# K-cache scoring phase rebuilt around four key-transpose buffers, half of them in the weight staging buffer, with the following projection phase and its weight loads reordered

A Trainium2 kernel in raw Bass, reviewed for correctness before it was run.

## The reference

~~~python
import jax, jax.numpy as jnp
from jax import lax
import numpy as np
D_MODEL = 2048
BATCH = 1
SEQ = 256
DEPTH = 2
DEC_BATCH = 8
DEC_SEQ = 4
PAST_LEN = 1024
PAGE_SIZE = 128
D_A = D_MODEL // 2
A_GROUPS = 8
A_CHUNK = 128
B_HEADS = 8
B_HEAD_DIM = (D_MODEL // 2) // B_HEADS
D_B = B_HEADS * B_HEAD_DIM
MOBA_BLOCK = 256
MOBA_TOPK = 3
Q_BLOCK = 128
D_C = D_MODEL
CONV_W = 31
N_AB = (DEPTH + 1) // 2
N_CONV = DEPTH // 2
EPS = 1e-6
NEG = -1e30
kernel_name = 'hybrid_chunkmlp_moba_conformer_decode_step'
def rmsnorm(x, g):
    xf = x.astype(jnp.float32)
    r = lax.rsqrt(jnp.mean(xf * xf, axis=-1, keepdims=True) + EPS)
    return (xf * r).astype(x.dtype) * g
def layernorm(x, g, b):
    xf = x.astype(jnp.float32)
    mu = jnp.mean(xf, axis=-1, keepdims=True)
    var = jnp.mean(jnp.square(xf - mu), axis=-1, keepdims=True)
    return ((xf - mu) * lax.rsqrt(var + EPS)).astype(x.dtype) * g + b
def adaln_mod(c, w, b):
    m = jax.nn.silu(c) @ w + b
    return jnp.split(m[:, None, :], 3, axis=-1)
def alibi_slopes():
    return jnp.asarray(np.array([2.0 ** (-8.0 * (h + 1) / B_HEADS) for h in range(B_HEADS)], np.float32))
def chunk_mix(u, v, ws, bs):
    bn, L, _ = u.shape
    n = min(L, A_CHUNK)
    nc = L // n
    w = ws[:, :n, :n] * jnp.tril(jnp.ones((n, n), ws.dtype))
    vr = v.reshape(bn, nc, n, A_GROUPS, D_A // A_GROUPS)
    mix = jnp.einsum('gts,bcsgd->bctgd', w, vr) + bs[:, :n].T[None, None, :, :, None]
    return u * mix.reshape(bn, L, D_A)
def moba_attend(q, kb, vb, t, slopes):
    H, NB = kb.shape[0], kb.shape[1]
    qf = q * (B_HEAD_DIM ** -0.5)
    kbar = jnp.mean(kb.astype(jnp.float32), axis=2)
    j = t // MOBA_BLOCK
    g = jnp.einsum('hqd,hnd->hqn', qf.astype(jnp.float32), kbar)
    past = jnp.arange(NB)[None, None, :] < j[None, :, None]
    g = jnp.where(past, g, NEG)
    _, top = lax.top_k(g, min(MOBA_TOPK, NB))
    top_valid = top < j[None, :, None]
    own = jnp.broadcast_to(j[None, :, None], (H, q.shape[1], 1)).astype(top.dtype)
    sel = jnp.concatenate([top, own], axis=-1)
    valid = jnp.concatenate([top_valid, jnp.ones(own.shape, bool)], axis=-1)
    hidx = jnp.arange(H)[:, None, None]
    ks = kb[hidx, sel]
    vs = vb[hidx, sel]
    pos = sel[..., None] * MOBA_BLOCK + jnp.arange(MOBA_BLOCK)
    dist = (t[None, :, None, None] - pos).astype(jnp.float32)
    s = jnp.einsum('hqd,hqnkd->hqnk', qf, ks).astype(jnp.float32) - slopes[:, None, None, None] * dist
    s = jnp.where(valid[..., None] & (dist >= 0), s, NEG)
    p = jax.nn.softmax(s.reshape(H, q.shape[1], -1), axis=-1).reshape(s.shape)
    return jnp.einsum('hqnk,hqnkd->hqd', p.astype(vs.dtype), vs)
def pad_to_block(x, axis):
    L = x.shape[axis]
    Lp = -(-L // MOBA_BLOCK) * MOBA_BLOCK
    pads = [(0, 0)] * x.ndim
    pads[axis] = (0, Lp - L)
    return jnp.pad(x, pads)
def moba_prompt(q, k, v, slopes):
    bn, S = q.shape[0], q.shape[1]
    kp, vp = pad_to_block(k, 1), pad_to_block(v, 1)
    nb = kp.shape[1] // MOBA_BLOCK
    kb = kp.reshape(bn, nb, MOBA_BLOCK, B_HEADS, B_HEAD_DIM).transpose(0, 3, 1, 2, 4)
    vb = vp.reshape(bn, nb, MOBA_BLOCK, B_HEADS, B_HEAD_DIM).transpose(0, 3, 1, 2, 4)
    nq = S // Q_BLOCK
    qb = q.reshape(bn, nq, Q_BLOCK, B_HEADS, B_HEAD_DIM).transpose(0, 1, 3, 2, 4)
    tq = jnp.arange(S, dtype=jnp.int32).reshape(nq, Q_BLOCK)
    def per_seq(args):
        qs, kbs, vbs = args
        return lax.map(lambda a: moba_attend(a[0], kbs, vbs, a[1], slopes), (qs, tq))
    out = lax.map(per_seq, (qb, kb, vb))
    return out.transpose(0, 1, 3, 2, 4).reshape(bn, S, D_B)
def moba_sample(q, k, v, cache_k, cache_v, page_table, slopes):
    db, ds = q.shape[0], q.shape[1]
    past = page_table.shape[1] * cache_k.shape[1]
    tq = past + jnp.arange(ds, dtype=jnp.int32)
    def per_seq(args):
        qs, kn, vn, pt = args
        kall = pad_to_block(jnp.concatenate([cache_k[pt].reshape(past, B_HEADS, B_HEAD_DIM), kn], axis=0), 0)
        vall = pad_to_block(jnp.concatenate([cache_v[pt].reshape(past, B_HEADS, B_HEAD_DIM), vn], axis=0), 0)
        nb = kall.shape[0] // MOBA_BLOCK
        kb = kall.reshape(nb, MOBA_BLOCK, B_HEADS, B_HEAD_DIM).transpose(2, 0, 1, 3)
        vb = vall.reshape(nb, MOBA_BLOCK, B_HEADS, B_HEAD_DIM).transpose(2, 0, 1, 3)
        return moba_attend(qs.transpose(1, 0, 2), kb, vb, tq, slopes)
    out = lax.map(per_seq, (q, k, v, page_table))
    return out.transpose(0, 2, 1, 3).reshape(db, ds, D_B)
def ab_project(h, w_in, ln_g, ln_b, ws, bs):
    widths = [D_A, D_A, D_A, D_B, D_B, D_B, D_B]
    idx = [int(i) for i in np.cumsum(widths)[:-1]]
    u_a, v_a, z_a, q_b, k_b, v_b, z_b = jnp.split(h @ w_in, idx, axis=-1)
    bn, L = h.shape[0], h.shape[1]
    vn = layernorm(jax.nn.gelu(v_a), ln_g, ln_b)
    y_a = chunk_mix(jax.nn.gelu(u_a), vn, ws, bs) * jax.nn.silu(z_a)
    shp = (bn, L, B_HEADS, B_HEAD_DIM)
    return y_a, q_b.reshape(shp), k_b.reshape(shp), v_b.reshape(shp), z_b, vn
def conv_mixer(h, w_in, conv_w, conv_b, ln_g, ln_b, w_out, prev):
    a, b, z = jnp.split(h @ w_in, 3, axis=-1)
    glu = a * jax.nn.sigmoid(b)
    full = jnp.concatenate([prev.astype(glu.dtype), glu], axis=1)
    y = lax.conv_general_dilated(full, conv_w[:, None, :].astype(full.dtype), window_strides=(1,), padding='VALID',
                                 dimension_numbers=('NWC', 'WIO', 'NWC'), feature_group_count=D_C) + conv_b
    y = jax.nn.silu(layernorm(y, ln_g, ln_b)) * jax.nn.silu(z)
    return y @ w_out, full[:, -(CONV_W - 1):]
def setup_inputs(seed: int = 0) -> dict:
    key = jax.random.key(seed)
    ks = jax.random.split(key, 32)
    f = jnp.float32
    n_pages = PAST_LEN // PAGE_SIZE
    n_phys = (DEC_BATCH * n_pages * 5) // 4
    nrm = lambda k, s, sc: jax.random.normal(k, s, f) * sc
    d_ab_in = 3 * D_A + 4 * D_B
    perm = jax.random.permutation(ks[5], n_phys)[:DEC_BATCH * n_pages]
    return {
        'x_prompt': nrm(ks[0], (BATCH, SEQ, D_MODEL), 1.0),
        'x_sample': nrm(ks[1], (DEC_BATCH, DEC_SEQ, D_MODEL), 1.0),
        'cache_b_k': nrm(ks[2], (N_AB, n_phys, PAGE_SIZE, B_HEADS, B_HEAD_DIM), 1.0),
        'cache_b_v': nrm(ks[3], (N_AB, n_phys, PAGE_SIZE, B_HEADS, B_HEAD_DIM), 1.0),
        'state_c_conv': nrm(ks[4], (N_CONV, DEC_BATCH, CONV_W - 1, D_C), 0.5),
        'page_table': perm.reshape(DEC_BATCH, n_pages).astype(jnp.int32),
        'c_prompt': nrm(ks[6], (BATCH, D_MODEL), 1.0),
        'c_sample': nrm(ks[7], (DEC_BATCH, D_MODEL), 1.0),
        'ada_w': nrm(ks[8], (DEPTH, D_MODEL, 3 * D_MODEL), 0.5 * D_MODEL ** -0.5),
        'ada_b': nrm(ks[9], (DEPTH, 3 * D_MODEL), 0.01),
        'norm_g': 1.0 + nrm(ks[10], (DEPTH, D_MODEL), 0.05),
        'ab_w_in': nrm(ks[11], (N_AB, D_MODEL, d_ab_in), D_MODEL ** -0.5),
        'a_ln_g': 1.0 + nrm(ks[12], (N_AB, D_A), 0.05),
        'a_ln_b': nrm(ks[13], (N_AB, D_A), 0.05),
        'a_ws': nrm(ks[14], (N_AB, A_GROUPS, A_CHUNK, A_CHUNK), A_CHUNK ** -0.5),
        'a_bs': 1.0 + nrm(ks[15], (N_AB, A_GROUPS, A_CHUNK), 0.1),
        'ab_w_out': nrm(ks[16], (N_AB, D_A + D_B, D_MODEL), (D_A + D_B) ** -0.5),
        'c_w_in': nrm(ks[17], (N_CONV, D_MODEL, 3 * D_C), D_MODEL ** -0.5),
        'c_conv_w': nrm(ks[18], (N_CONV, CONV_W, D_C), CONV_W ** -0.5),
        'c_conv_b': nrm(ks[19], (N_CONV, D_C), 0.01),
        'c_ln_g': 1.0 + nrm(ks[20], (N_CONV, D_C), 0.05),
        'c_ln_b': nrm(ks[21], (N_CONV, D_C), 0.05),
        'c_w_out': nrm(ks[22], (N_CONV, D_C, D_MODEL), D_C ** -0.5),
        'final_norm_g': 1.0 + nrm(ks[23], (D_MODEL,), 0.05),
    }
def reference(x_prompt, x_sample, cache_b_k, cache_b_v, state_c_conv, page_table, c_prompt, c_sample,
              ada_w, ada_b, norm_g, ab_w_in, a_ln_g, a_ln_b, a_ws, a_bs, ab_w_out,
              c_w_in, c_conv_w, c_conv_b, c_ln_g, c_ln_b, c_w_out, final_norm_g):
    slopes = alibi_slopes()
    xp, xs = x_prompt, x_sample
    k_p, v_p, k_s, v_s, av_s, cv_p, cv_s = [], [], [], [], [], [], []
    for layer in range(DEPTH):
        shp, scp, gtp = adaln_mod(c_prompt, ada_w[layer], ada_b[layer])
        shs, scs, gts = adaln_mod(c_sample, ada_w[layer], ada_b[layer])
        hp = rmsnorm(xp, norm_g[layer]) * (1.0 + scp) + shp
        hs = rmsnorm(xs, norm_g[layer]) * (1.0 + scs) + shs
        i = layer // 2
        if layer % 2 == 0:
            ya_p, qp, kp, vp, zp, _ = ab_project(hp, ab_w_in[i], a_ln_g[i], a_ln_b[i], a_ws[i], a_bs[i])
            ya_s, qs, kn, vn, zs, vas = ab_project(hs, ab_w_in[i], a_ln_g[i], a_ln_b[i], a_ws[i], a_bs[i])
            yb_p = moba_prompt(qp, kp, vp, slopes) * jax.nn.silu(zp)
            yb_s = moba_sample(qs, kn, vn, cache_b_k[i], cache_b_v[i], page_table, slopes) * jax.nn.silu(zs)
            yp = jnp.concatenate([ya_p, yb_p], axis=-1) @ ab_w_out[i]
            ys = jnp.concatenate([ya_s, yb_s], axis=-1) @ ab_w_out[i]
            k_p.append(kp); v_p.append(vp); k_s.append(kn); v_s.append(vn); av_s.append(vas)
        else:
            zero_prev = jnp.zeros((xp.shape[0], CONV_W - 1, D_C), hp.dtype)
            yp, sp = conv_mixer(hp, c_w_in[i], c_conv_w[i], c_conv_b[i], c_ln_g[i], c_ln_b[i], c_w_out[i], zero_prev)
            ys, ss = conv_mixer(hs, c_w_in[i], c_conv_w[i], c_conv_b[i], c_ln_g[i], c_ln_b[i], c_w_out[i], state_c_conv[i])
            cv_p.append(sp); cv_s.append(ss)
        xp = xp + gtp * yp
        xs = xs + gts * ys
    y_prompt = rmsnorm(xp, final_norm_g)
    y_sample = rmsnorm(xs, final_norm_g)
    return (y_prompt, y_sample, jnp.stack(k_p), jnp.stack(v_p), jnp.stack(k_s), jnp.stack(v_s),
            jnp.stack(av_s), jnp.stack(cv_p), jnp.stack(cv_s))
_drawn_inputs = setup_inputs
def setup_inputs(seed=0):
    import zlib
    import numpy as np
    out = dict(_drawn_inputs(seed))
    spreads = {}
    factors = {'ada_b': 3.653, 'a_bs': 5.728, 'c_conv_b': 8.0, 'c_ln_g': 8.0, 'c_ln_b': 8.0}
    for name, (base, spread) in spreads.items():
        noise = np.random.default_rng([zlib.crc32(name.encode()), seed]).standard_normal(out[name].shape)
        drawn = base * np.exp(spread * noise) if base else spread * noise
        out[name] = __import__('jax').numpy.asarray(drawn.astype(out[name].dtype))
    for name, factor in factors.items():
        out[name] = (out[name] * factor).astype(out[name].dtype)
    return out
~~~

## The kernel before

This version passed the check below.

Parts that the change does not touch are left out, as marked.

~~~python
from contextlib import ExitStack
import concourse.bass as bass
from concourse import mybir
F32 = mybir.dt.float32
F32R = mybir.dt.float32r
I32 = mybir.dt.int32
ACT = mybir.ActivationFunctionType
ALU = mybir.AluOpType
AX = mybir.AxisListType
P = 128
D = 2048
KC = D // P
SEQ = 256
NS, DS = 8, 4
SR0 = SEQ
R = SEQ + NS * DS
HEADS, HD = 8, 128
DA = 1024
GC = DA // P
PAGE, NPAGE = 128, 8
BLOCK = 256
NBLK = PAGE * NPAGE // BLOCK
PAST = PAGE * NPAGE
CW = 31
HALO = CW - 1
NC9 = 1 + NS
EPS = 1e-6
NEG = -1e30
QSCALE = HD ** -0.5
SLOPES = [2.0 ** (-8.0 * (h + 1) / HEADS) for h in range(HEADS)]
PAIRS_QKV, PAIRS_REST, PAIRS_OUT, PAIRS_AB, PAIRS_Z = 12, 16, 8, 16, 8
P_QKV = 0
P_REST = P_QKV + PAIRS_QKV
P_OUT0 = P_REST + PAIRS_REST
P_AB = P_OUT0 + PAIRS_OUT
P_Z = P_AB + PAIRS_AB
P_OUT1 = P_Z + PAIRS_Z
X_QKV = 8
X_K = X_QKV + 6
X_REST = X_K + 8
X_OUT0 = X_REST + 12
X_AB = X_OUT0 + 2
A_QKV, A_REST, A_OUT0, A_AB = 8, 14, 18, 20
TAPROWS = 72
EXPOS = HALO + DS
def trunk(nc, x_prompt, x_sample, cache_k, cache_v, state_conv, page_table, c_prompt, c_sample, ada_w, ada_b,
# ... lines 47 to 65 left out
    with ExitStack() as ctx:
        def sb(name, shape, dt=F32):
            return ctx.enter_context(nc.sbuf_tensor(name, shape, dt))
        def sem(name):
            return ctx.enter_context(nc.semaphore(name))
        XT = sb("XT", [P, KC, R])
        HH = sb("HH", [P, KC, R], F32R)
        HL = sb("HL", [P, KC, R], F32R)
        NACT = 56 * R
        ACTS = sb("ACTS", [P, NACT])
        WRAW = sb("WRAW", [P, 4, 4, 256])
        WHI = sb("WHI", [P, 4, 4, 256], F32R)
        WLO = sb("WLO", [P, 4, 4, 256], F32R)
        XR = sb("XR", [P, 4, 2048])
        CT = sb("CT", [P, KC, 32])
        ADA = sb("ADA", [P, 48, NC9])
        VT = sb("VT", [P, 208])
        IDENT = sb("IDENT", [P, P])
        ONES = sb("ONES", [P, P])
        SCR = sb("SCR", [P, 3 * R])
        CWT = sb("CWT", [P, KC, CW])
        PS = ctx.enter_context(nc.psum_tensor("PS", [P, 8, 512], F32))
        ACC = [0, 1, 2, 3]
        M0, M1, M2, M3 = 4, 5, 6, 7
        RB = SCR[:, 0:R]
        SQ = [SCR[:, R:2 * R], SCR[:, 2 * R:3 * R]]
        ADAS = SCR[:, R:R + 512]
        PTAB = SCR[0:1, R + 512:R + 576].bitcast(I32)
        RZ = SCR[:, 0:2]
        V_NORM = VT[:, 0:32]
        V_ALNG, V_ALNB = VT[:, 32:40], VT[:, 40:48]
        V_CB, V_CLNG, V_CLNB = VT[:, 48:64], VT[:, 64:80], VT[:, 80:96]
        V_FIN = VT[:, 96:112]
        V_ADAB = VT[:, 112:208]
        def A(lo, n, parts=P):
            return ACTS[0:parts, lo:lo + n]
        def chunks(first, n):
            return A(first * R, n * R).rearrange("p (c r) -> p c r", r=R)
        Q, K, V = chunks(0, 8), chunks(8, 8), chunks(16, 8)
        ZB, U, VA, ZA = chunks(24, 8), chunks(32, 8), chunks(40, 8), chunks(48, 8)
        XROW = [A(0, D), A(2048, D), A(4096, D, 32)]
        CROW = A(6144, D, 32)
        VROWS1, VROWS2 = A(8192, P, 112), A(8320, P, 96)
        CWROW = A(8448, D, CW)
        HOFF = KC * (SEQ + HALO + NS * EXPOS)
        HF = A(HOFF, KC * R).rearrange("p (c r) -> p c r", r=R)
        o = 24 * R
        KROW = [A(o, DA), A(o + 1024, DA), A(o + 2048, DA, 32)]
        VROW = [A(o + 3072, DA), A(o + 4096, DA)]
        PMASK = A(o + 5120, 384)
        PP = [A(o + 5504, 384), A(o + 5888, 384)]
        PPT = [A(o + 6272, 384), A(o + 6656, 384)]
        PST = A(o + 7040, 16)
        KT = A(o, 4096).rearrange("p (b j h n) -> p b j h n", b=2, j=4, h=2)
        QM = A(o + 4096, 2048).rearrange("p (s h c) -> p s h c", s=NS, h=HEADS)
        SROW = A(o + 6144, 1152)
        BIAS = A(o + 7296, 1024)
        KSM = A(o + 8320, 512)
        OWN = KSM[:, 0:64].rearrange("p (b n) -> p b n", b=2)
        GATE = KSM[:, 64:68]
        CMP = KSM[:, 68:84].rearrange("p (n m) -> p n m", n=4)
        PEN = KSM[:, 84:88]
        NMAX = KSM[:, 88:89]
        ZSUM = KSM[:, 89:90]
        QROW, SLROW = KSM[:, 90:91], KSM[:, 91:92]
        IOTA4 = KSM[:, 96:128]
        OMASK = KSM[:, 128:192].rearrange("p (b n) -> p b n", b=2)
        OTMP = KSM[:, 192:256].rearrange("p (b n) -> p b n", b=2)
        ROWSEED = KSM[:, 256:384]
        PT = A(8 * R, 2304).rearrange("p (b t c) -> p b t c", b=2, t=9)
        VNEW = A(16 * R, DA)
        OROW = A(16 * R + 1024, DA)
        PTS = A(16 * R + 2048, 256).rearrange("p (t c) -> p t c", t=2)
        WST = A(8 * R, 1024).rearrange("p (g t) -> p g t", g=GC)
        WSROW = A(8 * R + 1024, 1024).rearrange("p (g t) -> p g t", g=GC)
        W4 = A(8 * R + 2048, 128)
        VAROW = A(16 * R, 2048).rearrange("p (c n) -> p c n", c=2)
        BSB = A(24 * R, 1024).rearrange("p (g t) -> p g t", g=GC)
        AVROW = A(24 * R + 1024, DA, 32)
        GP = SEQ + HALO + NS * EXPOS
        GLU = A(0, KC * GP).rearrange("p (c n) -> p c n", n=GP)
        Y = HF
        STROW = [A(HOFF, D, 120), A(HOFF + D, D, 120)]
        EX = A(HOFF + KC * R, EXPOS * TAPROWS).rearrange("p (o l) -> p o l", l=TAPROWS)
        Z = XR[:].rearrange("p a n -> p (a n)")[:, 0:KC * R].rearrange("p (c r) -> p c r", r=R)
        YROW = [A(HOFF, D), A(HOFF + D, D), A(HOFF + 2 * D, D, 32)]
# ... lines 152 to 169 left out
        acc_free = sem("acc_free")
        x_rdy = [sem(f"x_rdy{c}") for c in range(4)]
        x_used = sem("x_used")
        ada_cp, ada_tr, ada_done = sem("ada_copied"), sem("ada_turned"), sem("ada_done")
        s_sq, s_sqmm = sem("squares_ready"), sem("squares_summed")
# ... lines 175 to 184 left out
        s_own, s_ownc = sem("own_scores"), sem("own_saved")
        kt_tr, kt_a, kt_d, ks_free = sem("kt_turned"), sem("kt_by_act"), sem("kt_by_dve"), sem("k_scores_read")
        ks_head = sem("k_head_pair_done")
        s_max, s_exp, s_ptt, s_ptc = sem("sm_max"), sem("sm_exp"), sem("probs_turned"), sem("probs_saved")
# ... lines 189 to 200 left out
        OUTS = [0]
        chain_n = {"act": 0, "dve": 0, "pool": 0}
        chain_sem = {"act": s_act, "dve": s_dve, "pool": s_pool}
        def link(eng, who, ins):
            chain_n[who] += 1
            ins.then_inc(chain_sem[who], 1)
            eng.wait_ge(chain_sem[who], chain_n[who])
        def bc(ap, shape):
            return ap.to_broadcast(shape)
        def part(ap):
            return ap.rearrange("p c (s i) -> p c s i", i=DS)
        def store(eng, dst, src):
            eng.dma_start(dst, src).then_inc(s_out, 16)
            OUTS[0] += 1
        def load_w(sp, p, c, w_v, col, first=False, turn=0):
            k = 4 * ((c + turn) % 4)
            if not first:
                sp.wait_ge(w_lo, 4 * (p - 1) + c + 1)
            sp.dma_start(WRAW[:, c], w_v[:, k:k + 4, bass.ds(col, 256)]).then_inc(w_raw[c], 16)
        def load_pair(sp, p, w_v, col, first=False, turn=0):
            for c in range(4):
                load_w(sp, p, c, w_v, col, first, turn)
        def split_hi(act, p, c, first=False):
            act.wait_ge(w_raw[c], 16 * p + 16)
            if not first:
                act.wait_ge(w_used, 4 * (p - 1) + c + 1)
            act.activation(WHI[:, c], WRAW[:, c], ACT.Copy).then_inc(w_hi, 1)
        def split_lo(eng, p, c):
            eng.wait_ge(w_hi, 4 * p + c + 1)
            eng.tensor_tensor(WLO[:, c], WRAW[:, c], WHI[:, c].bitcast(F32), ALU.subtract).then_inc(w_lo, 1)
        def split_hi4(act, p, first=False):
            for c in range(4):
                split_hi(act, p, c, first)
        def split_lo4(eng, p):
            for c in range(4):
                split_lo(eng, p, c)
        def products(pe, p, parity, inputs, first=False, turn=0):
            if not first:
                pe.wait_ge(acc_free, p - 1)
# ... lines 240 to 257 left out
        def add_gated(dve, p, parity, n, seq):
# ... lines 259 to 270 left out
            last.then_inc(acc_free, 1)
            dve.wait_ge(s_res2, (0 if seq is None else seq) + 1)
            xs = XT[:, bass.ds(n, 2), SR0:R]
            dve.tensor_tensor(xs, xs, tmp.rearrange("p c s i -> p c (s i)"), ALU.add).then_inc(s_res, 1)
        def load_ada(sp, quad, layer, col, first=False):
            for c in range(4):
                if not first:
                    sp.wait_ge(x_used, 4 * (quad - 1) + c + 1)
                for half in range(2):
                    k = 4 * c + 2 * half
                    sp.dma_start(XR[:, c, half * 1024:(half + 1) * 1024].rearrange("p (k n) -> p k n", k=2),
                                 ada_v[layer, :, k:k + 2, bass.ds(col, 512)]).then_inc(x_rdy[c], 16)
        def ada_sum_block(pe, quad, a, first=False):
            if not first:
                pe.wait_ge(ada_cp, a)
            for c in range(4):
                pe.wait_ge(x_rdy[c], 32 * quad + 32)
                for kk in range(4):
                    last = pe.matmul(PS[32 * kk:32 * kk + 32, M0, :], CT[:, 4 * c + kk, :],
                                     XR[:, c, kk * 512:(kk + 1) * 512], start=c == 0, stop=c == 3)
                last.then_inc(x_used, 1)
        def ada_copy(act, quad, a, first=False):
            act.wait_ge(x_used, 4 * quad + 4)
            if not first:
                act.wait_ge(ada_tr, a)
            act.activation(ADAS, PS[:, M0, :], ACT.Copy).then_inc(ada_cp, 1)
        def ada_turn(pe, a, first=False):
            pe.wait_ge(ada_cp, a + 1)
            if not first:
# ... lines 300 to 346 left out
        def modulate(act, hf_base, used):
            if used:
                act.wait_ge(w_used, used)
            for k in range(KC):
                act.wait_ge(s_hf, hf_base + k + 1)
                link(act, "act", act.activation(HF[:, k, 0:SEQ], HF[:, k, 0:SEQ], ACT.Identity,
                                                bias=ADA[:, k, 0:1], scale=ADA[:, 16 + k, 0:1]))
                act.activation(HH[:, k, :], HF[:, k, :], ACT.Copy).then_inc(s_hh, 1)
        def start_act(act):
            act.wait_ge(s_cz, 1)
# ... lines 357 to 390 left out
        def start_pe(pe):
# ... lines 392 to 403 left out
            pe.wait_ge(s_consts, 1)
            pe.transpose(PS[:, ACC[3], 0:P], ROWSEED, IDENT[:]).then_inc(s_setup_pe, 1)
            ada_sum_block(pe, 0, 0, first=True)
            ada_sum_block(pe, 1, 1)
# ... lines 408 to 427 left out
        def start_dve(dve):
# ... lines 429 to 448 left out
            for k in range(KC):
                dve.wait_ge(s_setup_pe, 5 + k)
                dve.tensor_copy(XT[:, k, :], PS[:, ACC[k % 4], 0:R]).then_inc(s_setup_cp, 1)
            with dve.Fori(4, 6) as a:
                ada_reduce(dve, a, a, 0)
# ... lines 454 to 521 left out
        ROW_FILLS = ([(K, rt, half) for rt in range(3) for half in range(2)]
                     + [(V, rt, half) for rt in range(2) for half in range(2)])
        def rows_pe(pe):
# ... lines 525 to 536 left out
            last.then_inc(s_rowt, 1)
        def row_copy(eng, f):
            t, rt, half = ROW_FILLS[f]
            rows = P if rt < 2 else NS * DS
            dst = (KROW if f < 6 else VROW)[rt][:, half * 512:(half + 1) * 512]
            eng.wait_ge(s_rowt, f + 1)
            if eng is nc.scalar:
                return nc.scalar.activation(dst, PS[0:rows, ACC[f % 4], :], ACT.Copy)
# ... lines 545 to 548 left out
        def rows_dve(dve):
            for f in range(1, 10, 2):
                row_copy(nc.vector, f).then_inc(s_rowc2, 1)
            dve.wait_ge(s_rowt, 11)
            link(dve, "dve", dve.memset(VNEW, 0.0))
# ... lines 554 to 562 left out
        def prompt_pe(pe):
# ... lines 564 to 567 left out
            for h in range(HEADS + 2):
# ... lines 569 to 575 left out
                if 0 <= g < HEADS:
# ... lines 577 to 579 left out
                    for t in range(3):
                        last = pe.transpose(PS[:, ACC[2 + g % 2], t * P:(t + 1) * P], PP[g % 2][:, t * P:(t + 1) * P], IDENT[:])
                    last.then_inc(s_pt, 1)
                g = h - 2
# ... lines 584 to 592 left out
        def pstat(h):
            return PST[:, 6 * (h % 2):6 * (h % 2) + 6]
        def prompt_act(act):
            for h in range(HEADS + 1):
# ... lines 597 to 602 left out
                if g >= 0:
                    act.wait_ge(s_pt, g + 1)
                    if g >= 2:
                        act.wait_ge(s_po, g - 1)
                    act.activation(PPT[g % 2], PS[:, ACC[2 + g % 2], 0:384], ACT.Copy).then_inc(s_pc, 1)
        def prompt_dve(dve):
            dve.wait_ge(s_pm, 1)
            for h in range(HEADS + 2):
                if h < HEADS:
# ... lines 612 to 614 left out
                    pp, st = PP[h % 2], pstat(h)
                    dve.scalar_tensor_tensor(pp, PMASK, SLOPES[h], PS[:, ACC[h % 2], 0:384], ALU.mult, ALU.add).then_inc(s_pb, 1)
                    dve.wait_ge(s_pb, h + 1)
                    dve.tensor_reduce(st[:, 0:1], pp[:, 0:P], AX.X, ALU.max, negate=True)
# ... lines 619 to 627 left out
                if 0 <= g < HEADS:
                    dve.wait_ge(s_po, g + 1)
                    dve.tensor_copy(Q[:, g, 0:SEQ], PS[:, (M2, M3)[g % 2], 0:SEQ]).then_inc(s_pf, 1)
        def load_pages(sp, quad, b, tp, cache):
            for j in range(4):
                sp.wait_ge(x_used, 4 * (quad - 1) + j + 1)
                for t in range(2):
                    page = sp.value_load(PTAB[0:1, bass.ds((4 * b + j) * NPAGE + 2 * tp + t, 1)],
                                         min_val=0, max_val=cache.shape[0] - 1)
                    sp.dma_start(XR[:, j, t * 1024:(t + 1) * 1024], cache[bass.ds(page, 1)]).then_inc(x_rdy[j], 16)
        def kphase_pe(pe):
            pe.wait_ge(s_qm, 1)
            for b in range(2):
                for h in range(HEADS):
                    for j in range(4):
                        last = pe.matmul(PS[32 * j:32 * j + 32, M1, 32 * b:32 * b + 32], QM[:, 4 * b + j, h, :],
                                         K[:, h, SR0:R], start=h == 0, stop=h == HEADS - 1)
            last.then_inc(s_own, 1)
            pe.sem_inc(ks_head, 1)
            pe.sem_inc(ks_head, 1)
            for b in range(2):
                with pe.Fori(0, 4) as tp:
                    q = 4 * b + tp
                    def turn(hh):
                        for j in range(4):
                            if hh == 0:
                                pe.wait_ge(x_rdy[j], 32 * (X_K + 1) + 32 * q)
                            pe.wait_ge((kt_a, kt_d)[j % 2], 8 * q + 2 * hh + j // 2 + 1)
                            for h2 in range(2):
                                for t in range(2):
                                    h = 2 * hh + h2
                                    last = pe.transpose(PS[:, ACC[j], (2 * h2 + t) * P:(2 * h2 + t + 1) * P],
                                                        XR[:, j, t * 1024 + h * P:t * 1024 + (h + 1) * P], IDENT[:])
                            last.then_inc(kt_tr, 1)
                    def score(hh):
                        if hh == 0:
                            pe.wait_ge(ks_free, q + 1)
                        pe.wait_ge(kt_a, 8 * q + 2 * hh + 4)
                        pe.wait_ge(kt_d, 8 * q + 2 * hh + 4)
                        for h2 in range(2):
                            h = 2 * hh + h2
                            for j in range(4):
                                last = pe.matmul(PS[32 * j:32 * j + 32, M0, 0:BLOCK], QM[:, 4 * b + j, h, :],
                                                 KT[:, hh % 2, j, h2, :], start=h == 0, stop=h == HEADS - 1)
                                if h == HEADS - 2:
                                    last.then_inc(x_used, 1)
                        last.then_inc(ks_head, 1)
                    turn(0)
                    turn(1)
                    score(0)
                    turn(2)
                    score(1)
                    turn(3)
                    score(2)
                    score(3)
                pe.wait_ge(s_exp, b + 1)
                pe.wait_ge(kt_a, 8 * (4 * b + 4) + 2)
                pe.wait_ge(kt_d, 8 * (4 * b + 4) + 2)
                for t in range(9):
                    last = pe.transpose(PS[:, ACC[t // 4], (t % 4) * P:(t % 4 + 1) * P], SROW[:, t * P:(t + 1) * P], IDENT[:])
                    if t in (3, 7, 8):
                        last.then_inc(s_ptt, 1)
                pe.wait_ge(s_ptc, 3 * b + 3)
        def kt_copy(eng, q, hh, j, sem_j):
            eng.wait_ge(kt_tr, 16 * q + 4 * hh + j + 1)
            eng.wait_ge(ks_head, 4 * q + hh + 1)
            dst = KT[:, hh % 2, j, :, :].rearrange("p h n -> p (h n)")
            if sem_j is kt_a:
                nc.scalar.activation(dst, PS[:, ACC[j], :], ACT.Copy).then_inc(kt_a, 1)
            else:
                nc.vector.tensor_copy(dst, PS[:, ACC[j], :]).then_inc(kt_d, 1)
        def kphase_act(act):
            act.wait_ge(s_pc, HEADS)
            act.wait_ge(s_pb, HEADS)
            act.wait_ge(s_kv, 16 * 6)
            act.sem_inc(kt_a, 1)
            act.sem_inc(kt_a, 1)
            for b in range(2):
                with act.Fori(0, 4) as tp:
                    for hh in range(4):
                        for j in (0, 2):
                            kt_copy(act, 4 * b + tp, hh, j, kt_a)
                act.wait_ge(s_max, b + 1)
                act.activation(SROW[:, 0:PAST + 32], SROW[:, 0:PAST + 32], ACT.Exp, bias=NMAX, accum_out=ZSUM).then_inc(s_exp, 1)
                for t in range(3):
                    act.wait_ge(s_ptt, 3 * b + t + 1)
                    n = 512 if t < 2 else P
                    act.activation(PT[:, b].rearrange("p t c -> p (t c)")[:, 512 * t:512 * t + n], PS[:, ACC[t], 0:n],
                                   ACT.Copy).then_inc(s_ptc, 1)
        def kphase_dve(dve):
            dve.wait_ge(s_po, HEADS)
# ... lines 719 to 726 left out
            dve.wait_ge(s_pc, HEADS)
            dve.sem_inc(kt_d, 1)
            dve.sem_inc(kt_d, 1)
            dve.sem_inc(ks_free, 1)
            dve.wait_ge(s_own, 1)
            dve.tensor_tensor(OWN, PS[:, M1, 0:64].rearrange("p (b n) -> p b n", b=2), OMASK, ALU.add).then_inc(s_ownc, 1)
            dve.wait_ge(s_ownc, 1)
            for b in range(2):
                with dve.Fori(0, 4) as tp:
                    q = 4 * b + tp
                    for hh in range(4):
                        for j in (1, 3):
                            kt_copy(dve, q, hh, j, kt_d)
                    dve.wait_ge(ks_head, 4 * q + 6)
                    dve.tensor_reduce(GATE[:, bass.ds(tp, 1)], PS[:, M0, 0:BLOCK], AX.X, ALU.add)
                    dve.tensor_tensor(SROW[:, bass.ds(BLOCK * tp, BLOCK)], PS[:, M0, 0:BLOCK],
                                      BIAS[:, bass.ds(BLOCK * tp, BLOCK)], ALU.add).then_inc(ks_free, 1)
                dve.wait_ge(ks_free, 4 * b + 5)
                for n in range(NBLK):
                    if n:
                        dve.tensor_scalar(CMP[:, n, 0:n], GATE[:, 0:n], GATE[:, n:n + 1], None, ALU.is_ge)
                    if n < NBLK - 1:
                        last = dve.tensor_scalar(CMP[:, n, n + 1:], GATE[:, n + 1:], GATE[:, n:n + 1], None, ALU.is_gt)
# ... lines 750 to 759 left out
                dve.wait_ge(s_ptt, 3 * b + 3)
        def v_products(pe, quad, v):
            pe.wait_ge(pts_rdy, v + 1)
            for j in range(4):
                pe.wait_ge(x_rdy[j], 32 * quad + 32)
            for t in range(2):
                for half in range(2):
                    for j in range(4):
                        last = pe.matmul(PS[32 * j:32 * j + 32, M2 + half, :], PTS[:, t, 32 * j:32 * j + 32],
                                         XR[:, j, t * 1024 + half * 512:t * 1024 + half * 512 + 512],
                                         start=False, stop=False, skip_group_check=True)
                        if t == 1 and half == 1:
                            last.then_inc(x_used, 1)
        def rest_pe(pe):
            for b in range(2):
                if b == 0:
                    pe.wait_ge(s_vz, 1)
                    pe.wait_ge(s_pf, HEADS)
                else:
                    pe.wait_ge(o_row, 1)
                    o_turn(pe)
                    pe.wait_ge(o_cp, 1)
                for half in range(2):
                    for j in range(4):
                        pe.matmul(PS[32 * j:32 * j + 32, M2 + half, :], PT[:, b, 8, 32 * j:32 * j + 32],
                                  VNEW[:, half * 512:half * 512 + 512], start=True, stop=False, skip_group_check=True)
                with pe.Fori(0, 2) as u:
                    quad, p, a = X_REST + 6 * b + 3 * u, P_REST + 8 * b + 4 * u, A_REST + 2 * b + u
                    ada_sum_block(pe, quad, a)
                    products(pe, p, 0, 0)
                    products(pe, p + 1, 1, 0)
                    ada_turn(pe, a)
                    v_products(pe, quad + 1, 4 * b + 2 * u)
                    products(pe, p + 2, 0, 0)
                    products(pe, p + 3, 1, 0)
                    v_products(pe, quad + 2, 4 * b + 2 * u + 1)
            pe.wait_ge(o_row, 2)
            o_turn(pe)
        def o_turn(pe):
            for h in range(HEADS):
                last = pe.transpose(PS[:, M2 + h // 4, (h % 4) * P:(h % 4 + 1) * P], OROW[:, h * P:(h + 1) * P], IDENT[:])
            last.then_inc(o_tr, 1)
        def rest_act(act):
            with act.Fori(0, 4) as u:
                p = P_REST + 4 * u
                split_hi4(act, p)
                ada_copy(act, X_REST + 3 * u, A_REST + u)
                split_hi4(act, p + 1)
                split_hi4(act, p + 2)
                split_hi4(act, p + 3)
        def o_out(dve, b):
            dve.wait_ge(x_used, 4 * (X_REST + 6 * b + 6))
            dve.tensor_scalar(OROW.rearrange("p (a n) -> p a n", a=2), PS[:, M2:M3 + 1, :], RZ[:, b:b + 1], None,
                              ALU.mult).then_inc(o_row, 1)
            dve.wait_ge(o_tr, b + 1)
            for h in range(HEADS):
                src = PS[:, M2 + h // 4, (h % 4) * P:(h % 4 + 1) * P].rearrange("p (j g q) -> p j g q", j=4, g=HEADS)[:, :, h, :]
                dst = Q[:, h, SR0 + 16 * b:SR0 + 16 * b + 16].rearrange("p (j q) -> p j q", j=4)
                last = dve.tensor_copy(dst, src)
            last.then_inc(o_cp, 1)
        def rest_dve(dve):
            for u in range(4):
                p, n = P_REST + 4 * u, 24 + 8 * u
                split_lo4(dve, p)
                if u:
                    copy_out(dve, p - 1, 1, n - 2)
                if u == 2:
                    o_out(dve, 0)
                split_lo4(dve, p + 1)
                copy_out(dve, p, 0, n)
                split_lo4(dve, p + 2)
                copy_out(dve, p + 1, 1, n + 2)
                ada_reduce(dve, A_REST + u, 8 + u, 0)
                split_lo4(dve, p + 3)
                copy_out(dve, p + 2, 0, n + 4)
            copy_out(dve, P_OUT0 - 1, 1, 54)
            split_lo4(dve, P_OUT0)
            o_out(dve, 1)
        def rest_pool(pool):
            pool.wait_ge(s_ptc, 6)
            for v in range(8):
                quad = X_REST + 3 * (v // 2) + 1 + v % 2
                if v:
                    last = quad - 1 if v % 2 else quad - 2
                    pool.wait_ge(x_used, 4 * last + 4)
                pool.tensor_copy(PTS, PT[:, v // 4, 2 * (v % 4):2 * (v % 4) + 2, :]).then_inc(pts_rdy, 1)
        MIXS = A(24 * R + 2048, 256).rearrange("p (g s t) -> p g s t", g=GC, s=NS)
        MIXT = A(16 * R + 2048, 256).rearrange("p (g s t) -> p g s t", g=GC, s=NS)
# ... lines 848 to 860 left out
        def gmlp_act(act):
            split_hi4(act, P_OUT0)
            act.wait_ge(acc_free, P_OUT0)
            act.activation(VA, VA, ACT.Gelu_apprx_tanh).then_inc(g_act, 1)
# ... lines 865 to 872 left out
            for k in range(GC):
                act.activation(HH[:, GC + k, :], Q[:, k, :], ACT.Copy).then_inc(s_hh, 1)
            for x in range(2):
                act.wait_ge(g_vt, 2 * x + 1)
                act.activation(VAROW[:, x, 0:512], PS[:, ACC[2 * x], :], ACT.Copy).then_inc(g_vca, 1)
            act.wait_ge(g_vt, 5)
            act.activation(AVROW[:, 0:512], PS[0:NS * DS, M2, :], ACT.Copy).then_inc(g_av, 1)
            for k in range(GC):
                act.wait_ge(g_ya, 1)
                act.activation(HH[:, k, :], VA[:, k, :], ACT.Copy).then_inc(s_hh, 1)
        def gmlp_pe(pe):
            pe.wait_ge(g_act, 1)
# ... lines 885 to 894 left out
            for c in range(2):
                for half in range(2):
                    for x in range(4):
                        last = pe.transpose(PS[:, ACC[2 * c + half], x * P:(x + 1) * P],
                                            VA[:, 4 * half + x, c * P:(c + 1) * P], IDENT[:])
                    last.then_inc(g_vt, 1)
# ... lines 901 to 913 left out
        def gmlp_dve(dve):
# ... lines 915 to 929 left out
            for x in range(2):
                dve.wait_ge(g_vt, 2 * x + 2)
                dve.tensor_copy(VAROW[:, x, 512:1024], PS[:, ACC[2 * x + 1], :]).then_inc(g_vcd, 1)
            dve.wait_ge(g_vt, 5)
            dve.tensor_copy(AVROW[:, 512:1024], PS[0:NS * DS, M3, :]).then_inc(g_av, 1)
# ... lines 935 to 1009 left out
        def state_act(act):
            for f in range(8):
# ... lines 1012 to 1014 left out
                act.activation(dst[:, :, 4 * t:4 * t + 4, 0:HALO],
                               PS[:, (M2, M3)[f % 2], 0:480].rearrange("p (c s w) -> p c s w", c=4, w=HALO),
                               ACT.Copy).then_inc(st_cp, 1)
        def norm1_act(act):
            split_hi4(act, P_AB)
# ... lines 1020 to 1047 left out
        def spread(act, m, piece, first=False):
            lo, hi = (0, 17) if piece == 0 else (17, EXPOS)
            if not first:
                act.wait_ge(s_tap, TAPN * (m - 1) + (17 if piece == 0 else TAPN))
            g = GLU[:, bass.ds(m, 1), :].rearrange("p c n -> p (c n)")
            gp = g[:, lo:]
            src = bass.AP(tensor=gp.tensor, offset=gp.offset, ap=[gp.ap[0], [1, hi - lo], [4, 64]])
            act.activation(EX[:, lo:hi, 0:64], src, ACT.Copy)
            srcs = g[:, SEQ + HALO:GP].rearrange("p (s o) -> p o s", o=EXPOS)[:, lo:hi, :]
            act.activation(EX[:, lo:hi, 64:TAPROWS], srcs, ACT.Copy).then_inc(s_ex, 1)
        TAPN = CW + 1
        def taps(dve, m, w0, w1):
# ... lines 1060 to 1177 left out
        YN = chunks(0, KC)
        CL = A(15072, KC * 62).rearrange("p (c n) -> p c n", n=62)
        CPROW = A(KC * R, D, 62)
# ... lines 1181 to 1216 left out
        def cln_act(act):
# ... lines 1218 to 1225 left out
            for k in range(KC + 2):
# ... lines 1227 to 1229 left out
                if k >= 2:
                    act.wait_ge(ln_z, k - 1)
                    act.activation(HH[:, k - 2, :], YN[:, k - 2, :], ACT.Copy).then_inc(s_hh, 1)
            act.wait_ge(cp_tr, 1)
            act.activation(CPROW.rearrange("p (a n) -> p a n", a=4), PS[0:62, 0:4, :], ACT.Copy).then_inc(cp_cp, 1)
        def out1_pe(pe):
            with pe.Fori(0, 4) as i:
                products(pe, P_OUT1 + 2 * i, 0, 3 * KC)
                products(pe, P_OUT1 + 2 * i + 1, 1, 3 * KC)
            sum_squares(pe, KC, 3 * KC + GC, M0)
            for f in range(12):
                rt, g = f // 4, f % 4
                rows = P if rt < 2 else NS * DS
                pe.wait_ge(f_row, 4 * g + 4)
                if f >= 8:
                    pe.wait_ge((f_cpa, f_cpd)[f % 2], (f - 8) // 2 + 1)
                for x in range(4):
                    bank = (ACC + [M1, M2, M3, M0])[f % 8]
                    last = pe.transpose(PS[0:rows, bank, x * P:(x + 1) * P], YF[:, 4 * g + x, rt * P:rt * P + rows], IDENT[:])
                last.then_inc(f_tr, 1)
        YF = chunks(0, KC)
        def out1_act(act):
            with act.Fori(1, 8) as i:
                split_hi4(act, P_OUT1 + i)
            act.wait_ge(s_res, 16)
            squares(act, XT, KC, 3 * KC + GC)
            root(act, 5)
            for f in range(0, 12, 2):
                final_copy(nc.scalar, act, f).then_inc(f_cpa, 1)
        def final_copy(eng, q, f):
            rt, g = f // 4, f % 4
            rows = P if rt < 2 else NS * DS
            q.wait_ge(f_tr, f + 1)
            dst, src = YROW[rt][:, g * 512:(g + 1) * 512], PS[0:rows, (ACC + [M1, M2, M3, M0])[f % 8], :]
            return eng.activation(dst, src, ACT.Copy) if eng is nc.scalar else eng.tensor_copy(dst, src)
        def out1_dve(dve):
            with dve.Fori(0, 4) as i:
# ... lines 1267 to 1272 left out
            for f in range(1, 12, 2):
                final_copy(nc.vector, dve, f).then_inc(f_cpd, 1)
        def out1_pool(pool):
            with pool.Fori(1, 8) as i:
# ... lines 1277 to 1279 left out
            for s in range(NS):
                store(pool, conv_sample[0, s, HALO - DS:HALO, :], CPROW[HALO + DS * s:HALO + DS * s + DS])
        def rest_col(n):
            return 256 * (24 + n if n < 4 else n - 4)
        @block.sync
        def _(sp):
            load_ada(sp, 0, 0, 0, first=True)
            load_pair(sp, 0, win_v, 12 * 256, first=True)
            with sp.Fori(1, 8) as a:
                load_ada(sp, a, 0, 512 * a)
            load_ada(sp, X_QKV, 1, 0)
            load_pair(sp, 1, win_v, 13 * 256)
            load_ada(sp, X_QKV + 1, 1, 512)
            with sp.Fori(1, 5) as i:
                load_pair(sp, 2 * i, win_v, (12 + 2 * i) * 256)
                load_pair(sp, 2 * i + 1, win_v, (13 + 2 * i) * 256)
                load_ada(sp, X_QKV + 1 + i, 1, 512 * (i + 1))
            load_pair(sp, 10, win_v, 22 * 256)
            load_pair(sp, 11, win_v, 23 * 256)
            load_pair(sp, P_REST, win_v, rest_col(0))
            sp.wait_ge(s_ptab, 16)
            for b in range(2):
                with sp.Fori(0, 4) as tp:
                    load_pages(sp, X_K + 4 * b + tp, b, tp, kc_v)
            load_ada(sp, X_REST, 0, 512 * 8)
            for u in range(4):
                p = P_REST + 4 * u
                if u:
                    load_pair(sp, p, win_v, rest_col(4 * u))
                load_pair(sp, p + 1, win_v, rest_col(4 * u + 1))
                load_pages(sp, X_REST + 3 * u + 1, u // 2, 2 * (u % 2), vc_v)
                load_pair(sp, p + 2, win_v, rest_col(4 * u + 2))
                load_pair(sp, p + 3, win_v, rest_col(4 * u + 3))
                load_pages(sp, X_REST + 3 * u + 2, u // 2, 2 * (u % 2) + 1, vc_v)
                if u < 3:
                    load_ada(sp, X_REST + 3 * u + 3, 0, 512 * (9 + u))
            load_ada(sp, X_OUT0, 1, 512 * 6)
            for i in range(8):
                load_pair(sp, P_OUT0 + i, wout_v, 256 * i, turn=2)
                if i in (1, 5):
                    load_ada(sp, X_OUT0 + 1 + i // 4, 1, 512 * (7 + i // 4))
            for i in range(4):
                for s in range(4):
                    d = 2 * i + s // 2
                    load_pair(sp, P_AB + 4 * i + s, cin_v, 256 * d + D * (s % 2))
                if i < 3:
                    load_ada(sp, X_AB + i + 1, 1, 512 * (9 + i))
            with sp.Fori(0, 8) as i:
                load_pair(sp, P_Z + i, cin_v, 2 * D + 256 * i)
            with sp.Fori(0, 8) as i:
                load_pair(sp, P_OUT1 + i, cout_v, 256 * i)
            sp.wait_ge(f_cpa, 2)
            sp.wait_ge(f_cpd, 2)
# ... lines 1333 to 1357 left out
        def _(act):
# ... lines 1359 to 1371 left out
            out1_act(act)
        @block.vector
        def _(dve):
            start_dve(dve)
# ... lines 1376 to 1401 left out
def kernel(**inputs):
# ... lines 1403 to 1412 left out
    for name in names:
        a = np.ascontiguousarray(inputs[name])
        arrays["in_" + name] = a
        args.append(nc.dram_tensor("in_" + name, a.shape, mybir.dt.from_np(a.dtype), kind="ExternalInput").ap())
    for i, shape in enumerate(outs):
        args.append(nc.dram_tensor(f"out_{i}", shape, F32, kind="ExternalOutput").ap())
# ... lines 1419 to 1422 left out
~~~

## The change

The key phase of decode attention now turns each loaded slot of cache pages completely, one slot after another, before any score is computed. A page slot therefore goes back to the loader as soon as its transposes are done. The turned keys of all four head pairs must be held at once, so `KT` gains a second half in `WRAW`, and the first remaining weight pair is loaded only after the last score. The rest phase is software-pipelined: the first pair of each unit is multiplied ahead of the unit's modulation sum, and the rescale and placement of the attention output are split around a weight split.

~~~diff
--- before.py
+++ after.py
@@ -115,9 +115,10 @@
         PMASK = A(o + 5120, 384)
         PP = [A(o + 5504, 384), A(o + 5888, 384)]
         PPT = [A(o + 6272, 384), A(o + 6656, 384)]
         PST = A(o + 7040, 16)
-        KT = A(o, 4096).rearrange("p (b j h n) -> p b j h n", b=2, j=4, h=2)
+        KT = [A(o, 4096).rearrange("p (b j h n) -> p b j h n", b=2, j=4, h=2),
+              WRAW[:].rearrange("p c k n -> p (c k n)").rearrange("p (b j h n) -> p b j h n", b=2, j=4, h=2)]
         QM = A(o + 4096, 2048).rearrange("p (s h c) -> p s h c", s=NS, h=HEADS)
         SROW = A(o + 6144, 1152)
         BIAS = A(o + 7296, 1024)
         KSM = A(o + 8320, 512)
@@ -642,72 +643,60 @@
                     for j in range(4):
                         last = pe.matmul(PS[32 * j:32 * j + 32, M1, 32 * b:32 * b + 32], QM[:, 4 * b + j, h, :],
                                          K[:, h, SR0:R], start=h == 0, stop=h == HEADS - 1)
             last.then_inc(s_own, 1)
-            pe.sem_inc(ks_head, 1)
-            pe.sem_inc(ks_head, 1)
+            for _ in range(4):
+                pe.sem_inc(ks_head, 1)
             for b in range(2):
                 with pe.Fori(0, 4) as tp:
                     q = 4 * b + tp
-                    def turn(hh):
-                        for j in range(4):
-                            if hh == 0:
-                                pe.wait_ge(x_rdy[j], 32 * (X_K + 1) + 32 * q)
-                            pe.wait_ge((kt_a, kt_d)[j % 2], 8 * q + 2 * hh + j // 2 + 1)
+                    for j in range(4):
+                        pe.wait_ge(x_rdy[j], 32 * (X_K + 1) + 32 * q)
+                        for hh in range(4):
+                            pe.wait_ge((kt_a, kt_d)[hh % 2], 8 * q + 2 * j + hh // 2 + 1)
                             for h2 in range(2):
                                 for t in range(2):
                                     h = 2 * hh + h2
-                                    last = pe.transpose(PS[:, ACC[j], (2 * h2 + t) * P:(2 * h2 + t + 1) * P],
+                                    last = pe.transpose(PS[:, ACC[hh], (2 * h2 + t) * P:(2 * h2 + t + 1) * P],
                                                         XR[:, j, t * 1024 + h * P:t * 1024 + (h + 1) * P], IDENT[:])
+                                    if j and h == 0 and t == 0:
+                                        last.then_inc(x_used, 1)
                             last.then_inc(kt_tr, 1)
-                    def score(hh):
-                        if hh == 0:
-                            pe.wait_ge(ks_free, q + 1)
-                        pe.wait_ge(kt_a, 8 * q + 2 * hh + 4)
-                        pe.wait_ge(kt_d, 8 * q + 2 * hh + 4)
+                    pe.wait_ge(ks_free, q + 1)
+                    for hh in range(4):
+                        pe.wait_ge((kt_a, kt_d)[hh % 2], 8 * q + 9 + hh // 2)
                         for h2 in range(2):
                             h = 2 * hh + h2
                             for j in range(4):
                                 last = pe.matmul(PS[32 * j:32 * j + 32, M0, 0:BLOCK], QM[:, 4 * b + j, h, :],
-                                                 KT[:, hh % 2, j, h2, :], start=h == 0, stop=h == HEADS - 1)
-                                if h == HEADS - 2:
+                                                 KT[hh // 2][:, hh % 2, j, h2, :], start=h == 0, stop=h == HEADS - 1)
+                                if h == 0 and j == 0:
                                     last.then_inc(x_used, 1)
                         last.then_inc(ks_head, 1)
-                    turn(0)
-                    turn(1)
-                    score(0)
-                    turn(2)
-                    score(1)
-                    turn(3)
-                    score(2)
-                    score(3)
                 pe.wait_ge(s_exp, b + 1)
                 pe.wait_ge(kt_a, 8 * (4 * b + 4) + 2)
                 pe.wait_ge(kt_d, 8 * (4 * b + 4) + 2)
                 for t in range(9):
                     last = pe.transpose(PS[:, ACC[t // 4], (t % 4) * P:(t % 4 + 1) * P], SROW[:, t * P:(t + 1) * P], IDENT[:])
                     if t in (3, 7, 8):
                         last.then_inc(s_ptt, 1)
                 pe.wait_ge(s_ptc, 3 * b + 3)
-        def kt_copy(eng, q, hh, j, sem_j):
-            eng.wait_ge(kt_tr, 16 * q + 4 * hh + j + 1)
+        def kt_wait(eng, q, j, hh):
+            eng.wait_ge(kt_tr, 16 * q + 4 * j + hh + 1)
             eng.wait_ge(ks_head, 4 * q + hh + 1)
-            dst = KT[:, hh % 2, j, :, :].rearrange("p h n -> p (h n)")
-            if sem_j is kt_a:
-                nc.scalar.activation(dst, PS[:, ACC[j], :], ACT.Copy).then_inc(kt_a, 1)
-            else:
-                nc.vector.tensor_copy(dst, PS[:, ACC[j], :]).then_inc(kt_d, 1)
+            return KT[hh // 2][:, hh % 2, j, :, :].rearrange("p h n -> p (h n)")
         def kphase_act(act):
             act.wait_ge(s_pc, HEADS)
             act.wait_ge(s_pb, HEADS)
             act.wait_ge(s_kv, 16 * 6)
             act.sem_inc(kt_a, 1)
             act.sem_inc(kt_a, 1)
             for b in range(2):
                 with act.Fori(0, 4) as tp:
-                    for hh in range(4):
-                        for j in (0, 2):
-                            kt_copy(act, 4 * b + tp, hh, j, kt_a)
+                    for j in range(4):
+                        for hh in (0, 2):
+                            dst = kt_wait(act, 4 * b + tp, j, hh)
+                            act.activation(dst, PS[:, ACC[hh], :], ACT.Copy).then_inc(kt_a, 1)
                 act.wait_ge(s_max, b + 1)
                 act.activation(SROW[:, 0:PAST + 32], SROW[:, 0:PAST + 32], ACT.Exp, bias=NMAX, accum_out=ZSUM).then_inc(s_exp, 1)
                 for t in range(3):
                     act.wait_ge(s_ptt, 3 * b + t + 1)
@@ -733,12 +722,13 @@
             dve.wait_ge(s_ownc, 1)
             for b in range(2):
                 with dve.Fori(0, 4) as tp:
                     q = 4 * b + tp
-                    for hh in range(4):
-                        for j in (1, 3):
-                            kt_copy(dve, q, hh, j, kt_d)
-                    dve.wait_ge(ks_head, 4 * q + 6)
+                    for j in range(4):
+                        for hh in (1, 3):
+                            dst = kt_wait(dve, q, j, hh)
+                            dve.tensor_copy(dst, PS[:, ACC[hh], :]).then_inc(kt_d, 1)
+                    dve.wait_ge(ks_head, 4 * q + 8)
                     dve.tensor_reduce(GATE[:, bass.ds(tp, 1)], PS[:, M0, 0:BLOCK], AX.X, ALU.add)
                     dve.tensor_tensor(SROW[:, bass.ds(BLOCK * tp, BLOCK)], PS[:, M0, 0:BLOCK],
                                       BIAS[:, bass.ds(BLOCK * tp, BLOCK)], ALU.add).then_inc(ks_free, 1)
                 dve.wait_ge(ks_free, 4 * b + 5)
@@ -770,8 +760,9 @@
                                          start=False, stop=False, skip_group_check=True)
                         if t == 1 and half == 1:
                             last.then_inc(x_used, 1)
         def rest_pe(pe):
+            products(pe, P_REST, 0, 0)
             for b in range(2):
                 if b == 0:
                     pe.wait_ge(s_vz, 1)
                     pe.wait_ge(s_pf, HEADS)
@@ -782,36 +773,44 @@
                 for half in range(2):
                     for j in range(4):
                         pe.matmul(PS[32 * j:32 * j + 32, M2 + half, :], PT[:, b, 8, 32 * j:32 * j + 32],
                                   VNEW[:, half * 512:half * 512 + 512], start=True, stop=False, skip_group_check=True)
-                with pe.Fori(0, 2) as u:
-                    quad, p, a = X_REST + 6 * b + 3 * u, P_REST + 8 * b + 4 * u, A_REST + 2 * b + u
-                    ada_sum_block(pe, quad, a)
-                    products(pe, p, 0, 0)
-                    products(pe, p + 1, 1, 0)
-                    ada_turn(pe, a)
-                    v_products(pe, quad + 1, 4 * b + 2 * u)
-                    products(pe, p + 2, 0, 0)
-                    products(pe, p + 3, 1, 0)
-                    v_products(pe, quad + 2, 4 * b + 2 * u + 1)
+                if b == 0:
+                    with pe.Fori(0, 2) as u:
+                        rest_unit(pe, u)
+                        products(pe, P_REST + 4 * u + 4, 0, 0)
+                else:
+                    rest_unit(pe, 2)
+                    products(pe, P_REST + 12, 0, 0)
+                    rest_unit(pe, 3)
             pe.wait_ge(o_row, 2)
             o_turn(pe)
+        def rest_unit(pe, u):
+            quad, p = X_REST + 3 * u, P_REST + 4 * u
+            ada_sum_block(pe, quad, A_REST + u)
+            products(pe, p + 1, 1, 0)
+            ada_turn(pe, A_REST + u)
+            v_products(pe, quad + 1, 2 * u)
+            products(pe, p + 2, 0, 0)
+            products(pe, p + 3, 1, 0)
+            v_products(pe, quad + 2, 2 * u + 1)
         def o_turn(pe):
             for h in range(HEADS):
                 last = pe.transpose(PS[:, M2 + h // 4, (h % 4) * P:(h % 4 + 1) * P], OROW[:, h * P:(h + 1) * P], IDENT[:])
             last.then_inc(o_tr, 1)
         def rest_act(act):
             with act.Fori(0, 4) as u:
                 p = P_REST + 4 * u
                 split_hi4(act, p)
+                split_hi4(act, p + 1)
                 ada_copy(act, X_REST + 3 * u, A_REST + u)
-                split_hi4(act, p + 1)
                 split_hi4(act, p + 2)
                 split_hi4(act, p + 3)
-        def o_out(dve, b):
+        def o_scale(dve, b):
             dve.wait_ge(x_used, 4 * (X_REST + 6 * b + 6))
             dve.tensor_scalar(OROW.rearrange("p (a n) -> p a n", a=2), PS[:, M2:M3 + 1, :], RZ[:, b:b + 1], None,
                               ALU.mult).then_inc(o_row, 1)
+        def o_place(dve, b):
             dve.wait_ge(o_tr, b + 1)
             for h in range(HEADS):
                 src = PS[:, M2 + h // 4, (h % 4) * P:(h % 4 + 1) * P].rearrange("p (j g q) -> p j g q", j=4, g=HEADS)[:, :, h, :]
                 dst = Q[:, h, SR0 + 16 * b:SR0 + 16 * b + 16].rearrange("p (j q) -> p j q", j=4)
@@ -823,19 +822,22 @@
                 split_lo4(dve, p)
                 if u:
                     copy_out(dve, p - 1, 1, n - 2)
                 if u == 2:
-                    o_out(dve, 0)
+                    o_scale(dve, 0)
                 split_lo4(dve, p + 1)
+                if u == 2:
+                    o_place(dve, 0)
                 copy_out(dve, p, 0, n)
                 split_lo4(dve, p + 2)
                 copy_out(dve, p + 1, 1, n + 2)
                 ada_reduce(dve, A_REST + u, 8 + u, 0)
                 split_lo4(dve, p + 3)
                 copy_out(dve, p + 2, 0, n + 4)
             copy_out(dve, P_OUT0 - 1, 1, 54)
             split_lo4(dve, P_OUT0)
-            o_out(dve, 1)
+            o_scale(dve, 1)
+            o_place(dve, 1)
         def rest_pool(pool):
             pool.wait_ge(s_ptc, 6)
             for v in range(8):
                 quad = X_REST + 3 * (v // 2) + 1 + v % 2
@@ -1295,24 +1297,25 @@
                 load_pair(sp, 2 * i + 1, win_v, (13 + 2 * i) * 256)
                 load_ada(sp, X_QKV + 1 + i, 1, 512 * (i + 1))
             load_pair(sp, 10, win_v, 22 * 256)
             load_pair(sp, 11, win_v, 23 * 256)
-            load_pair(sp, P_REST, win_v, rest_col(0))
             sp.wait_ge(s_ptab, 16)
             for b in range(2):
                 with sp.Fori(0, 4) as tp:
                     load_pages(sp, X_K + 4 * b + tp, b, tp, kc_v)
             load_ada(sp, X_REST, 0, 512 * 8)
+            sp.wait_ge(ks_head, 4 + 4 * 8)
+            load_pair(sp, P_REST, win_v, rest_col(0))
+            load_pair(sp, P_REST + 1, win_v, rest_col(1))
             for u in range(4):
                 p = P_REST + 4 * u
-                if u:
-                    load_pair(sp, p, win_v, rest_col(4 * u))
-                load_pair(sp, p + 1, win_v, rest_col(4 * u + 1))
+                load_pair(sp, p + 2, win_v, rest_col(4 * u + 2))
                 load_pages(sp, X_REST + 3 * u + 1, u // 2, 2 * (u % 2), vc_v)
-                load_pair(sp, p + 2, win_v, rest_col(4 * u + 2))
                 load_pair(sp, p + 3, win_v, rest_col(4 * u + 3))
                 load_pages(sp, X_REST + 3 * u + 2, u // 2, 2 * (u % 2) + 1, vc_v)
                 if u < 3:
+                    load_pair(sp, p + 4, win_v, rest_col(4 * u + 4))
+                    load_pair(sp, p + 5, win_v, rest_col(4 * u + 5))
                     load_ada(sp, X_REST + 3 * u + 3, 0, 512 * (9 + u))
             load_ada(sp, X_OUT0, 1, 512 * 6)
             for i in range(8):
                 load_pair(sp, P_OUT0 + i, wout_v, 256 * i, turn=2)
~~~

## The check

The check is the build for the chip, then a run in the instruction-level simulator with its race detector on. The run must end, and the outputs must be finite and agree with the reference within bounds. The ways it can end:

A. it passes
B. a data race: two accesses to the same memory (SBUF, PSUM or DRAM) that nothing orders, a PSUM bank conflict among them
C. a semaphore race: a wait that different increments can meet, or an increment or clear that is not ordered with a wait and can change what the wait sees
D. deadlock or hang: instructions wait on each other for ever, whether the build finds the cycle, the simulator stops, or the run times out
E. NaN or inf turns up in an output or on the way
F. wrong values: finite, but they differ from the reference by more than the check allows
G. a read of memory that was never written or still holds another tile's data, or an access out of bounds
H. the build refuses the kernel: no space, an operand or instruction that the hardware rules do not allow, or a check of the builder such as low-precision accumulation
I. the chip stops the program with an error

## The review, before the run

**`WRAW` as `KT[1]` (least trusted).**
- Entry: the last earlier user is pair 11. ACT and DVE write `KT[1]` only after `eng.wait_ge(kt_tr, 16 * q + 4 * j + hh + 1)`. PE issues those transposes after the products of pair 11, which consume that pair's `WLO`, so every read of `WRAW` by the splits is already over.
- Exit: `sp.wait_ge(ks_head, 4 + 4 * 8)` asks for 36. Four seeds plus 4 per trip over 8 trips is exactly 36, so the reload follows the last score matmul. The copies are ordered through `kt_a`/`kt_d` and PE.
- No visible code splits pair 12 before `rest_act` and `rest_dve`, so the later load starves nobody.
- Shape: 4·4·256 = 4096 floats, matching `(b j h n)` with n = 256, in F32.

**`kt_a`/`kt_d`.** Each has 2 seeds and 8 increments per trip.
- ACT's order is (j, hh=0), (j, hh=2). The copy for j=3, hh=0 brings the count to 8q+9, and hh=2 brings it to 8q+10. DVE does the same for hh 1 and 3. The score wait `8 * q + 9 + hh // 2` matches.
- The bank wait `8 * q + 2 * j + hh // 2 + 1` equals the count after the previous copy from `ACC[hh]`; at q=1, j=0, hh=0 it is 9.
- Each bank has one evacuating engine and PE waits for it, so no two engines meet in a bank.
- The seeds still guard the same banks against prompt-phase readers.
- The closing wait, 8(4b+4)+2, equals 2+32(b+1).

**`ks_head`/`ks_free`.** Slot hh on trip q needs the previous trip's score: 4+4(q−1)+hh+1 = 4q+hh+1, as written. DVE's 4q+8 means all four scores of the trip. `ks_free` holds 1+q before trip q, so `M0` is not overwritten early.

**`x_used`.**
- There are four increments per quad: the first transpose of j=1, 2 and 3, then the first score matmul. The n-th frees slot n−1.
- This relies on PE completing in order, which the Trainium skill's TensorE page states for matmuls. `ada_sum_block` and `v_products` already rely on it.
- None of these instructions is also the one carrying `kt_tr` or `ks_head`.
- The `x_rdy` totals, 32(X_K+1)+32q, are unchanged.

**`KT[0]`.** It is the same 4096 floats as before, behind `s_kv`. DVE's first copy needs `kt_tr` ≥ 2. The first of those transposes needed an ACT seed issued after `s_kv`.

**Rest phase, order and deadlock.**
- PE multiplies pairs 12 to 27 once each, in order, with alternating parity. `products(12)` overwrites ACC banks only after `s_ptc` reaches 6.
- `products(16)` needs `acc_free` 15, which `copy_out(14)` supplies. `products(20)` needs 19, supplied by `copy_out(18)`.
- ACT now blocks on `split_hi4(p+1)` before `ada_copy`. That needs the load of pair p+1 and `products(p)`, which PE issues before the modulation sum. PE's `ada_turn` comes after `products(p+1)`, so there is no cycle.
- SP's load of pair 17 waits for the low split of 16. PE's `products(16)` does not need the modulation load queued behind it.
- At u=2, DVE runs `split_lo4(20)`, `o_scale(0)`, `split_lo4(21)`, `o_place(0)`. The split of 21 needs `products(20)`, which PE issues before waiting on `o_row`, and SP's load of 21, which needs only the split of 20. It closes.
- `M2`/`M3`: `o_row` orders the scaled read before the transposes, and `o_cp` orders the placement before the next `start=True`.

**Indices.** `rest_col` covers 0 to 15 once each. `2 * u`, `A_REST + u` and `X_REST + 3 * u` equal the old expressions in b and u. `copy_out` overwrites `KT[0]` and `QM` only after products that follow the scores on PE.

**Numerics and initialisation.** The head order of the score sums is unchanged, and all 16 (hh, j) blocks are written before use.

What remains is a hidden user of `WRAW`, or a hidden wait on `ks_head` with the old offset. Nothing shown suggests either.

Chances: A 88%, B 4%, C 1%, D 3%, E 0.5%, F 1.5%, G 0.5%, H 1%, I 0.5%.

Forecast: A

## The result

The version passed the check.

## Which parts matter

Each of these was run through the same check:

- the change without its part at lines 119 to 647 (from `KT = A(o, 4096).rearrange("p (b j h n) -> p b j h n", b=2, j=4, h=2)`) of the kernel before: was refused by the build ("IndexError: too many indices for AP: access pattern is 4-dimensional, but 5 were indexed /   line 1421, in kernel: trunk(nc, *args) /   line 1343, in trunk: @block.tensor")

## Why

The key phase holds because three semaphore families count out exactly and the borrowed weight buffer is fenced at both ends. The slips named below were not run; only the part removal at the end was.

**Borrowing `WRAW`.** ACT writes `KT[1]` for `hh` 2 and DVE writes it for `hh` 3, each only after `eng.wait_ge(kt_tr, 16 * q + 4 * j + hh + 1)`. PE produces those transposes after it has multiplied pair 11, so the splits that read `WRAW` are over. This step leans on the left-out body of `products`; the clean run agrees with it.

At the other end stands `sp.wait_ge(ks_head, 4 + 4 * 8)`. Four seeds plus 4 increments over 8 trips make 36, so the last score matmul has completed. `load_pair` would not have protected this. Its own wait, on `w_lo` of pair 11, is already met. Leaving `load_pair(sp, P_REST, ...)` in its old place would let weights that had landed be overwritten by turned keys before `rest_act` splits them.

**`ks_head` seeds.** Four live slots need four seeds. With the old two, trip 0 would stall. ACT copies slot (j=0, hh=0), which takes `kt_a` to 3, then waits for `ks_head` ≥ 3. PE reaches the transposes for j=1, hh=2 and waits for `kt_a` ≥ 4. PE's next `ks_head` increment comes later, after a score, so neither would move.

**Scores against copies.** After j=3, hh=0 the ACT count is 2 + 8q + 7 = 8q+9, and after hh=2 it is 8q+10. DVE matches this for hh 1 and 3, so `8 * q + 9 + hh // 2` waits for every slot of its head pair. One less would let PE read the j=3 block while it is being written.

**`M0`.** DVE's wait moved to `4 * q + 8`, which is four seeds plus all four scores of the trip. The old `4 * q + 6` would now mean two scores, and DVE could read the bank while PE accumulates into it. `pe.wait_ge(ks_free, q + 1)` guards the next overwrite.

**Returning page slots.** The first transpose of j=1, 2 and 3 frees slots 0, 1 and 2, and the first score matmul frees slot 3. That is four `x_used` increments per quad, as the loader expects. It is safe because PE completes matmuls in program order, and a transpose is a matmul.

**Rest phase.** ACT's earlier `split_hi4(act, p + 1)` needs the load of that pair and `products` of p, which PE issues before the modulation sum. At u=2 in `rest_dve`, PE has `products(pe, P_REST + 8, 0, 0)` ahead of its wait on `o_row` in code order. DVE's `split_lo4` of pair 21, between `o_scale` and `o_place`, is therefore not held up by `o_turn`.

**The part removed.** Without the part at lines 119 to 647, `KT` stays a single five-dimensional access pattern. `KT[hh // 2]` drops one axis, and five indices then meet four dimensions. The build refused it with "access pattern is 4-dimensional, but 5 were indexed", under `@block.tensor`. That removal also covers the seed lines, but the build stopped before any semaphore ran. It shows that the list form and the new indexing belong together, and nothing about the seeds or the fence on `WRAW`.

The evidence does not settle whether each remaining wait is necessary, nor whether the reorder gains time.

## On a chip

No run on a chip is shown. The early return of page slots rests on PE finishing matmuls in issue order, which the Trainium skill's TensorE page reports from hardware traces; that an early slot return paired with fresh page DMAs behaves the same on silicon, and whether it is faster, is not run.

## The review in hindsight

The forecast was right. The step that decided it was the treatment of `WRAW`: the review found the earlier users, showed that `kt_tr` puts the copies behind them, and then counted "Four seeds plus 4 per trip over 8 trips is exactly 36" against the loader's new wait.

The `kt_a`/`kt_d` arithmetic closed the other large risk, by following the new (j, hh) copy order rather than assuming the old one. The `x_used` paragraph named the assumption the early release needs, in-order PE completion, and tied it to existing uses. The u=2 trace of DVE, PE and SP closed the likeliest deadlock.

The residual doubt it stated, a hidden user of `WRAW` or a hidden old-offset wait on `ks_head`, lay in left-out lines, and the passing run answers it for this kernel.

## What to carry to other kernels

When a kernel borrows a staging buffer for another phase, check both ends: the last old reader before the first borrowed write, and the last borrowed read before the next load. The buffer's usual semaphore may already be satisfied and protect nothing. When the number of live slots changes, recount the seeds and every wait on that semaphore together, on all engines. When a buffer changes from one access pattern to a list of them, its definition and every indexing site must change at once; here the build refused the half-done form.
